# Mixer: two of the six weight-panel residual subtractions per iteration moved from GpSimd to the Vector engine

A Trainium2 kernel in raw Bass, reviewed for correctness before it was run.

## The reference

~~~python
import jax, jax.numpy as jnp
from jax import lax
import numpy as np
D_MODEL = 1024
BATCH = 1
SEQ = 1024
DEPTH = 1
CHUNK = 64
N_MEM = 256
RMS_EPS = 1e-6
ATT_HEADS = 16
ATT_KV_HEADS = 2
ATT_HEAD_DIM = 64
ATT_GROUP = ATT_HEADS // ATT_KV_HEADS
ATT_DIM = ATT_HEADS * ATT_HEAD_DIM
KV_DIM = ATT_KV_HEADS * ATT_HEAD_DIM
ATT_WINDOW = 128
WIN_CHUNKS = ATT_WINDOW // CHUNK
BAND = WIN_CHUNKS * CHUNK
NEG_INF = -1e30
RWKV_HEAD = 64
RWKV_HEADS = D_MODEL // RWKV_HEAD
RWKV_DIM = RWKV_HEADS * RWKV_HEAD
LORA_W = 64
LORA_A = 64
LORA_G = 128
RWKV_SHIFT_SIZES = (RWKV_DIM, RWKV_DIM, RWKV_DIM, LORA_W, LORA_A, LORA_G)
RWKV_SHIFT_DIM = 3 * RWKV_DIM + LORA_W + LORA_A + LORA_G
GN_EPS = 64e-5
IN_SIZES = (ATT_DIM, KV_DIM, KV_DIM, RWKV_SHIFT_DIM, D_MODEL, D_MODEL)
D_IN = ATT_DIM + 2 * KV_DIM + RWKV_SHIFT_DIM + 2 * D_MODEL
X_HEADS = 4
X_HEAD_DIM = D_MODEL // X_HEADS
D_FF = 2816
kernel_name = 'hybrid_swa_sinks_rwkv7_macaron_block'
def _split(z, sizes):
    return jnp.split(z, [int(s) for s in np.cumsum(sizes)[:-1]], axis=-1)
def rmsnorm(x, g):
    xf = x.astype(jnp.float32)
    y = xf * lax.rsqrt(jnp.mean(xf * xf, axis=-1, keepdims=True) + RMS_EPS)
    return (y * g.astype(jnp.float32)).astype(x.dtype)
def swiglu(h, w_gate, w_up, w_down):
    return (jax.nn.silu(h @ w_gate) * (h @ w_up)) @ w_down
def token_shift_mix(z, mu):
    prev = jnp.pad(z, ((0, 0), (1, 0), (0, 0)))[:, :-1]
    return z + (prev - z) * mu
def alibi_slopes(n):
    return 2.0 ** (-8.0 * jnp.arange(1, n + 1, dtype=jnp.float32) / n)
def window_gqa_sinks(q, k, v, sinks):
    b, s, _ = q.shape
    nc = s // CHUNK
    pad = BAND - CHUNK
    qc = q.reshape(b, nc, CHUNK, ATT_KV_HEADS, ATT_GROUP, ATT_HEAD_DIM)
    kp = jnp.pad(k, ((0, 0), (pad, 0), (0, 0))).reshape(b, nc + WIN_CHUNKS - 1, CHUNK, ATT_KV_HEADS, ATT_HEAD_DIM)
    vp = jnp.pad(v, ((0, 0), (pad, 0), (0, 0))).reshape(b, nc + WIN_CHUNKS - 1, CHUNK, ATT_KV_HEADS, ATT_HEAD_DIM)
    kb = jnp.concatenate([kp[:, j:j + nc] for j in range(WIN_CHUNKS)], axis=2)
    vb = jnp.concatenate([vp[:, j:j + nc] for j in range(WIN_CHUNKS)], axis=2)
    scores = jnp.einsum('bcqhgd,bckhd->bchgqk', qc, kb).astype(jnp.float32) * (ATT_HEAD_DIM ** -0.5)
    qi = jnp.arange(CHUNK)[:, None]
    kj = jnp.arange(BAND)[None, :]
    dist = jnp.abs(qi + pad - kj).astype(jnp.float32)
    slopes = alibi_slopes(ATT_HEADS).reshape(ATT_KV_HEADS, ATT_GROUP)
    scores = scores - slopes[:, :, None, None] * dist
    key_pos = jnp.arange(nc)[:, None] * CHUNK + jnp.arange(BAND)[None, :] - pad
    scores = jnp.where((key_pos >= 0)[None, :, None, None, None, :], scores, NEG_INF)
    sink = jnp.broadcast_to(sinks.astype(jnp.float32).reshape(ATT_KV_HEADS, ATT_GROUP, 1, 1),
                            scores.shape[:-1] + (1,))
    probs = jax.nn.softmax(jnp.concatenate([scores, sink], axis=-1), axis=-1)[..., :BAND]
    out = jnp.einsum('bchgqk,bckhd->bcqhgd', probs.astype(v.dtype), vb)
    return out.reshape(b, s, ATT_DIM)
def rwkv7_time_mix(zr, zk, zv, uw, ua, ug, w0, w2, a0, a2, g2, k_k, k_a, r_k, ln_w, ln_b):
    b, s, _ = zr.shape
    f32 = jnp.float32
    def heads(t):
        return t.reshape(b, s, RWKV_HEADS, RWKV_HEAD)
    w_log = -jax.nn.softplus(-(w0 + jnp.tanh(uw) @ w2)) - 0.5
    decay = jnp.exp(-jnp.exp(w_log.astype(f32)))
    a = jax.nn.sigmoid(a0 + ua @ a2)
    g = jax.nn.sigmoid(ug) @ g2
    kk = heads(zk * k_k).astype(f32)
    kk = kk / jnp.maximum(jnp.sqrt(jnp.sum(kk * kk, axis=-1, keepdims=True)), 1e-12)
    k = zk * (1 + (a - 1) * k_a)
    r_h, k_h, v_h = heads(zr), heads(k), heads(zv)
    a_h = heads(a).astype(f32)
    seq_in = tuple(jnp.moveaxis(t.astype(f32), 1, 0)
                   for t in (r_h, heads(decay), k_h, v_h, -kk, kk * a_h))
    def step(state, inp):
        r_t, w_t, k_t, v_t, a_t, b_t = inp
        sa = jnp.einsum('bhvk,bhk->bhv', state, a_t)
        state = state * w_t[:, :, None, :] + sa[..., None] * b_t[:, :, None, :] + v_t[..., None] * k_t[:, :, None, :]
        return state, jnp.einsum('bhvk,bhk->bhv', state, r_t)
    s0 = jnp.zeros((b, RWKV_HEADS, RWKV_HEAD, RWKV_HEAD), f32)
    _, y = lax.scan(step, s0, seq_in)
    y = jnp.moveaxis(y, 0, 1)
    mu = jnp.mean(y, axis=-1, keepdims=True)
    var = jnp.mean(jnp.square(y - mu), axis=-1, keepdims=True)
    y = ((y - mu) * lax.rsqrt(var + GN_EPS)).reshape(b, s, RWKV_DIM)
    y = y * ln_w.astype(f32) + ln_b.astype(f32)
    bonus = jnp.sum((r_h * k_h * r_k).astype(f32), axis=-1, keepdims=True) * v_h.astype(f32)
    y = y + bonus.reshape(b, s, RWKV_DIM)
    return (y * g.astype(f32)).astype(zr.dtype)
def memory_cross_attention(h, m, w_cq, w_ckv, w_co):
    b, s, _ = h.shape
    q = (h @ w_cq).reshape(b, s, X_HEADS, X_HEAD_DIM)
    mk, mv = _split(m @ w_ckv, (D_MODEL, D_MODEL))
    mk = mk.reshape(b, -1, X_HEADS, X_HEAD_DIM)
    mv = mv.reshape(b, -1, X_HEADS, X_HEAD_DIM)
    scores = jnp.einsum('bshd,bmhd->bhsm', q, mk).astype(jnp.float32) * (X_HEAD_DIM ** -0.5)
    probs = jax.nn.softmax(scores, axis=-1)
    out = jnp.einsum('bhsm,bmhd->bshd', probs.astype(mv.dtype), mv).reshape(b, s, D_MODEL)
    return out @ w_co
def setup_inputs(seed: int = 0) -> dict:
    key = jax.random.key(seed)
    ks = jax.random.split(key, 32)
    f32 = jnp.float32
    def nrm(k, shape, scale):
        return jax.random.normal(k, shape, f32) * scale
    def gain(k, shape):
        return 1.0 + nrm(k, shape, 0.02)
    L, D = DEPTH, D_MODEL
    return {
        'x': nrm(ks[0], (BATCH, SEQ, D), 1.0),
        'mem': nrm(ks[1], (BATCH, N_MEM, D), 1.0),
        'ffn1_norm': gain(ks[2], (L, D)),
        'ffn1_w_gate': nrm(ks[3], (L, D, D_FF), D ** -0.5),
        'ffn1_w_up': nrm(ks[4], (L, D, D_FF), D ** -0.5),
        'ffn1_w_down': nrm(ks[5], (L, D_FF, D), D_FF ** -0.5),
        'mix_norm': gain(ks[6], (L, D)),
        'w_in': nrm(ks[7], (L, D, D_IN), D ** -0.5),
        'attn_sinks': nrm(ks[8], (L, ATT_HEADS), 0.5),
        'rwkv_mu': jax.random.uniform(ks[9], (L, RWKV_SHIFT_DIM), f32),
        'rwkv_w0': jax.random.uniform(ks[10], (L, RWKV_DIM), f32, -6.0, 0.0),
        'rwkv_w2': nrm(ks[11], (L, LORA_W, RWKV_DIM), 0.1 * LORA_W ** -0.5),
        'rwkv_a0': nrm(ks[12], (L, RWKV_DIM), 0.1),
        'rwkv_a2': nrm(ks[13], (L, LORA_A, RWKV_DIM), LORA_A ** -0.5),
        'rwkv_g2': nrm(ks[14], (L, LORA_G, RWKV_DIM), LORA_G ** -0.5),
        'rwkv_k_k': 0.85 + nrm(ks[15], (L, RWKV_DIM), 0.05),
        'rwkv_k_a': 1.0 + nrm(ks[16], (L, RWKV_DIM), 0.05),
        'rwkv_r_k': nrm(ks[17], (L, RWKV_HEADS, RWKV_HEAD), 0.1),
        'rwkv_ln_w': gain(ks[18], (L, RWKV_DIM)),
        'rwkv_ln_b': nrm(ks[19], (L, RWKV_DIM), 0.02),
        'w_out': nrm(ks[20], (L, D, D), D ** -0.5),
        'cross_norm': gain(ks[21], (L, D)),
        'mem_norm': gain(ks[22], (L, D)),
        'w_cq': nrm(ks[23], (L, D, D), D ** -0.5),
        'w_ckv': nrm(ks[24], (L, D, 2 * D), D ** -0.5),
        'w_co': nrm(ks[25], (L, D, D), D ** -0.5),
        'ffn2_norm': gain(ks[26], (L, D)),
        'ffn2_w_gate': nrm(ks[27], (L, D, D_FF), D ** -0.5),
        'ffn2_w_up': nrm(ks[28], (L, D, D_FF), D ** -0.5),
        'ffn2_w_down': nrm(ks[29], (L, D_FF, D), D_FF ** -0.5),
        'final_norm': gain(ks[30], (D,)),
    }
def reference(x, mem, ffn1_norm, ffn1_w_gate, ffn1_w_up, ffn1_w_down, mix_norm, w_in, attn_sinks,
              rwkv_mu, rwkv_w0, rwkv_w2, rwkv_a0, rwkv_a2, rwkv_g2, rwkv_k_k, rwkv_k_a, rwkv_r_k,
              rwkv_ln_w, rwkv_ln_b, w_out, cross_norm, mem_norm, w_cq, w_ckv, w_co,
              ffn2_norm, ffn2_w_gate, ffn2_w_up, ffn2_w_down, final_norm):
    for l in range(DEPTH):
        x = x + 0.5 * swiglu(rmsnorm(x, ffn1_norm[l]), ffn1_w_gate[l], ffn1_w_up[l], ffn1_w_down[l])
        h = rmsnorm(x, mix_norm[l])
        q, k, v, z_rwkv, gate_a, gate_b = _split(h @ w_in[l], IN_SIZES)
        zr, zk, zv, uw, ua, ug = _split(token_shift_mix(z_rwkv, rwkv_mu[l]), RWKV_SHIFT_SIZES)
        o_a = window_gqa_sinks(q, k, v, attn_sinks[l])
        o_b = rwkv7_time_mix(zr, zk, zv, uw, ua, ug, rwkv_w0[l], rwkv_w2[l], rwkv_a0[l], rwkv_a2[l],
                             rwkv_g2[l], rwkv_k_k[l], rwkv_k_a[l], rwkv_r_k[l], rwkv_ln_w[l], rwkv_ln_b[l])
        merged = jax.nn.sigmoid(gate_a) * o_a + jax.nn.sigmoid(gate_b) * o_b
        x = x + merged @ w_out[l]
        x = x + memory_cross_attention(rmsnorm(x, cross_norm[l]), rmsnorm(mem, mem_norm[l]),
                                       w_cq[l], w_ckv[l], w_co[l])
        x = x + 0.5 * swiglu(rmsnorm(x, ffn2_norm[l]), ffn2_w_gate[l], ffn2_w_up[l], ffn2_w_down[l])
    return rmsnorm(x, final_norm)
_drawn_inputs = setup_inputs
def setup_inputs(seed=0):
    import zlib
    import numpy as np
    out = dict(_drawn_inputs(seed))
    spreads = {}
    factors = {'ffn1_norm': 5.924,
     'mix_norm': 4.68,
     'attn_sinks': 64.0,
     'rwkv_w2': 27.523,
     'rwkv_a0': 5.778,
     'rwkv_k_k': 22.445,
     'rwkv_k_a': 4.031,
     'rwkv_ln_w': 64.0,
     'rwkv_ln_b': 64.0,
     'cross_norm': 8.0,
     'mem_norm': 8.0,
     'ffn2_norm': 30.035,
     'final_norm': 7.686}
    for name, (base, spread) in spreads.items():
        noise = np.random.default_rng([zlib.crc32(name.encode()), seed]).standard_normal(out[name].shape)
        drawn = base * np.exp(spread * noise) if base else spread * noise
        out[name] = __import__('jax').numpy.asarray(drawn.astype(out[name].dtype))
    for name, factor in factors.items():
        out[name] = (out[name] * factor).astype(out[name].dtype)
    return out
~~~

## The kernel before

This version passed the check below.

Parts that the change does not touch are left out, as marked.

~~~python
import concourse.bass as bass
from concourse import mybir
from contextlib import ExitStack
import numpy as np
F32 = mybir.dt.float32
F32R = mybir.dt.float32r
ACT = mybir.ActivationFunctionType
ALU = mybir.AluOpType
AX = mybir.AxisListType
ds = bass.ds
P = 128
SBUF_WORDS = 53200
BASE_WORDS = 10306
D = 1024
KT = D // P
T = 1024
HALF = 512
NF = 2816 // P
CH = 64
NC = HALF // CH
PAIRS = 8
NMEM = 256
MT = NMEM // P
XH = 4
RMS_EPS = 1e-6
GN_EPS = 64e-5
LEVELS = [2, 4, 8, 16, 32]
C_DECAY = -0.5 * float(np.exp(-0.5))
PAR = ["ffn1_norm", "mix_norm", "cross_norm", "mem_norm", "ffn2_norm", "final_norm", "mu_r", "mu_k", "mu_v",
       "w0", "a0", "k_k", "k_a", "r_k", "ln_w", "ln_b", "sink"]
NPAR = len(PAR)
COLS = {"q": 0, "ak": 1024, "av": 1152, "r": 1280, "k": 2304, "v": 3328, "u": 4352, "ug": 4480, "ga": 4608,
# ... lines 33 to 54 left out
def build(nc, d, out, x_spill, m_spill, h_spill):
    table, where = constants()
    ctx = ExitStack()
    with ctx:
        def sem(name):
            return ctx.enter_context(nc.semaphore(name))
        BASE = BASE_WORDS
        arena = ctx.enter_context(nc.sbuf_tensor("arena", [P, BASE], F32))
        opened = []
        work = [None]
        bank = ctx.enter_context(nc.psum_tensor("bank", [P, 8, 512], F32))
# ... lines 66 to 92 left out
        def open_work(scope):
            work[0] = scope.enter_context(nc.sbuf_tensor(f"work{len(opened)}", [P, SBUF_WORDS - BASE], F32))
# ... lines 95 to 138 left out
        class Norm:
# ... lines 140 to 187 left out
            def subtract_low(self, eng, ops, kt):
                eng.wait_ge(self.high, KT * self.s0 + kt + 1)
                for (high, at, n), (low, _, _) in zip(self.pieces(0), self.pieces(1)):
                    last = ops.tensor_tensor(low[:, kt], self.sq[kt % 2][:, at:at + n], high[:, kt].bitcast(F32),
                                             ALU.subtract)
                last.then_inc(self.low[kt % 2], 1)
            def pe(self, pe):
# ... lines 195 to 236 left out
        def ffn(done, w_gate, w_up, w_down, norm_name):
            GROUPS = NF // 2
# ... lines 239 to 241 left out
            work[0] = scope.enter_context(nc.sbuf_tensor(f"ffn_work{done}", [P, n_f32], F32))
            raw = [open_ffn(KT, P) for _ in range(3)]
            sg = open_ffn(2, T)
            def two_parts(name, *dims):
                return [scope.enter_context(nc.sbuf_tensor(f"{name}_{part}{done}", [P, *dims], F32R))
# ... lines 247 to 255 left out
            def load(sp, g, i):
                dst = raw[i % 3]
                if i < 4:
                    src = (wg, wu)[i % 2][:, :, i // 2 * P:][:, :, ds(g * (2 * P), P)]
# ... lines 260 to 262 left out
            with nc.Block() as block:
# ... lines 264 to 274 left out
                def _(pool):
# ... lines 276 to 281 left out
                    def subtract_low(g, i):
                        pool.wait_ge(s_high, g * 6 + (sp0 + i + 1))
                        nc.gpsimd.tensor_tensor(w[1][:, i], raw[i % 3], w[0][:, i].bitcast(F32),
                                                ALU.subtract).then_inc(s_low, 1)
                    for i in range(3):
                        subtract_low(0, i)
# ... lines 288 to 328 left out
                def _(act):
                    A = nc.scalar.activation
                    def round_high(g, i):
# ... lines 332 to 334 left out
                        else:
                            act.wait_ge(s_down, g * 16 + (d0 + 16))
                        A(w[0][:, i], raw[i % 3], ACT.Copy).then_inc(s_high, 1)
                    def activate(g, f):
                        for n in range(2):
# ... lines 340 to 367 left out
                def _(dve):
                    V = nc.vector
                    nrm.dve(dve)
                    with dve.Fori(0, GROUPS) as g:
                        for u in range(4):
# ... lines 373 to 378 left out
                            V.tensor_tensor(a[1][:, f, tok], sg[:, f, tok], a[0][:, f, tok].bitcast(F32),
                                            ALU.subtract).then_inc(s_al, 1)
                        for v in range(16):
                            n, o = v // 8, v % 8
# ... lines 383 to 402 left out
        THREE = ((0, 0), (0, 1), (1, 0))
        PARTS = ("high", "low")
        scope = ExitStack()
        w_in = panels(d["w_in"])
        KEEP_WORDS = 2 * (CH + T) + (T // CH) * P + 2 * T
        kept = Space(scope.enter_context(nc.sbuf_tensor("mix_kept", [P, KEEP_WORDS], F32)))
        hA = [scope.enter_context(nc.sbuf_tensor(f"mix_h_{part}", [P, KT, HALF], F32R)) for part in PARTS]
        pw = [scope.enter_context(nc.sbuf_tensor(f"mix_panel_{part}", [P, 2, KT, P], F32R)) for part in PARTS]
# ... lines 411 to 415 left out
        def shared():
            own = ExitStack()
            hB = [own.enter_context(nc.sbuf_tensor(f"mix_h2_{part}", [P, KT, HALF], F32R)) for part in PARTS]
            space = Space(own.enter_context(nc.sbuf_tensor("shared_work", [P, free_words - 2 * KT * HALF], F32)))
# ... lines 420 to 422 left out
            vT = space(CH + T)
            raw = space(2, T + 1)
            diff = space(T)
            s_pan = [sem(f"shared_panel_loaded{j}") for j in range(3)]
# ... lines 427 to 432 left out
            LOADS = [2, 2, 1, 1, 1]
            with nc.Block() as block:
# ... lines 435 to 457 left out
                def _(pool):
                    def subtract_panel(j):
                        pool.wait_ge(s_phigh, j + 1)
                        nc.gpsimd.tensor_tensor(pw[1][:, j % 2], panel[j % 3], pw[0][:, j % 2].bitcast(F32),
                                                ALU.subtract).then_inc(s_plow, 1)
                    nc.gpsimd.memset(kd[:, :, 0:CH], 0.0).then_inc(s_pad, 1)
                    nc.gpsimd.memset(vT[:, 0:CH], 0.0).then_inc(s_pad, 1)
                    nc.gpsimd.memset(raw[:, :, 0:1], 0.0).then_inc(s_pad, 1)
                    subtract_panel(0)
                    subtract_panel(1)
                    nrm.pool(pool)
                    for j in range(2, 5):
                        subtract_panel(j)
                @block.tensor
                def _(pe):
                    nrm.pe(pe)
                    for j in range(5):
# ... lines 475 to 477 left out
                        for kt in range(KT):
                            if j == 0:
                                nrm.wait(pe, kt)
                            for n in range(2):
                                for wp, hp in THREE:
                                    last = nc.tensor.matmul(bank[:, 2 * (j % 3) + n, :], pw[wp][:, j % 2, kt],
                                                            h[hp][n][:, kt], start=kt + wp + hp == 0,
                                                            stop=kt == KT - 1 and wp == 1)
# ... lines 486 to 495 left out
                def _(act):
                    def round_panel(j):
                        act.wait_ge(s_pan[j % 3], loaded(j))
                        if j >= 2:
                            act.wait_ge(s_ready, j - 1)
                        nc.scalar.activation(pw[0][:, j % 2], panel[j % 3], ACT.Copy).then_inc(s_phigh, 1)
                    def first_panels(kt):
                        if 3 <= kt < 5:
                            round_panel(kt - 3)
                    nrm.act(act, None, first_panels)
                    dst = [kd[:, 0, CH:], kd[:, 1, CH:], vT[:, CH:], raw[:, 0, 1:], raw[:, 1, 1:]]
                    for j in range(5):
                        act.wait_ge(s_ready, j + 1)
# ... lines 509 to 518 left out
                def _(dve):
                    nrm.dve(dve)
                    dve.wait_ge(s_pad, 3)
                    for j, dst in enumerate([uT, ugT]):
                        dve.wait_ge(s_stored, 4 + j)
                        nc.vector.tensor_sub(diff[:], raw[:, j, 0:T], raw[:, j, 1:T + 1]).then_inc(s_mix, 1)
                        dve.wait_ge(s_mix, 2 * j + 1)
                        nc.vector.scalar_tensor_tensor(out=dst[:], in0=diff[:], scalar=par_u[:, j:j + 1],
                                                       in1=raw[:, j, 1:T + 1], op0=ALU.mult,
                                                       op1=ALU.add).then_inc(s_mix, 1)
                        dve.wait_ge(s_mix, 2 * j + 2)
# ... lines 530 to 539 left out
        def mixer():
            own = ExitStack()
            a = Space(xT.rearrange("p a b -> p (a b)"))
            a2 = Space(own.enter_context(nc.sbuf_tensor("mix_work", [P, free_words], F32)))
            ITER = 2 * PAIRS
            PROJ = ["k", "r", "v", "q", "ga", "gb"]
            NP = len(PROJ)
            UNITS = ITER * NP
            raw = [a(KT, P) for _ in range(2)]
            prob, prob_t = a(NC, P), a(NC, P)
            base, before = ([a(NC, P) for _ in range(2)] for _ in range(2))
# ... lines 551 to 582 left out
            def S(name):
                if name not in sems:
                    sems[name] = own.enter_context(nc.semaphore(name))
# ... lines 586 to 597 left out
            ZB, TB, XB = (F2, F3), (P0, P1), (F0, F1)
            SCORES, FIRST_CHAIN = 8, 4
            SLOTS = SCORES + 4 * len(LEVELS)
            assert SLOTS == FIRST_CHAIN + 3 * NC
            TERMS = 3 * KT
# ... lines 603 to 611 left out
            def col(unit):
                return COLS[PROJ[unit % NP]] + (unit // NP % PAIRS) * P
            with nc.Block() as block:
                @block.sync
                def _(sp):
                    def load(unit):
                        if unit >= UNITS:
                            return
                        if unit >= 2:
                            sp.wait_ge(S("panel_low"), unit - 1)
                        sp.dma_start(raw[unit % 2][:], w_in[:, :, col(unit):col(unit) + P]).then_inc(
                            s_raw[unit % 2], 16)
                    def load_lora(i):
# ... lines 625 to 634 left out
                    def load_second_half():
                        sp.wait_ge(S("proj_ready"), NP * PAIRS)
                        for kt in range(KT):
                            for w in range(2):
# ... lines 639 to 642 left out
                    load_lora(0)
                    for unit in range(2, NP + 2):
                        load(unit)
                    for i in range(ITER + 2):
                        if i + 1 < ITER:
                            load(NP * (i + 1) + 2)
                            load_lora(i + 1)
                            for j in range(3, NP + 2):
                                load(NP * (i + 1) + j)
                        if i == PAIRS - 2:
                            load_second_half()
                        if i > 1:
                            write_merged(i - 2)
                    for j in range(2):
                        sp.wait_ge(s_mw[j], 16 * PAIRS)
                @block.gpsimd
                def _(pool):
                    G = nc.gpsimd
                    def subtract_panel(unit):
                        if unit < UNITS:
                            pool.wait_ge(S("panel_high"), unit + 1)
                            G.tensor_tensor(pw[1][:, unit % 2], raw[unit % 2], pw[0][:, unit % 2].bitcast(F32),
                                            ALU.subtract).then_inc(S("panel_low"), 1)
                    def next_panel(i, j):
                        if i + 1 < ITER:
                            subtract_panel(NP * (i + 1) + j + 2)
                    def prepare(i):
                        p, live, out = i % PAIRS, i < ITER, i > 1
                        if live:
                            pool.wait_ge(S("proj_stored"), NP * i + 3)
                            if i < PAIRS:
                                G.tensor_copy(zsave[:, :, p:p + 1], zraw[:, :, HALF:HALF + 1]).then_inc(
                                    S("edge_copied"), 1)
                            else:
                                G.tensor_copy(zraw[:, :, 0:1], zsave[:, :, p:p + 1]).then_inc(S("edge_copied"), 1)
                            pool.wait_ge(S("edge_copied"), i + 1)
                            if i > 0:
                                pool.wait_ge(S("rk_ready"), i)
                                pool.wait_ge(S("bonus_used"), i)
                                pool.wait_ge(S("v_tok_ready"), i)
                            for j in range(3):
                                G.tensor_tensor(mixed[j][:], zraw[:, j, 0:HALF], zraw[:, j, 1:1 + HALF],
                                                ALU.subtract).then_inc(S("diff_ready"), 1)
                            pool.wait_ge(S("cum_ready"), i + 1)
                            G.tensor_tensor(pex[:], cum[:], ld[:], ALU.subtract).then_inc(
                                S("cum_before_ready"), 1)
                        next_panel(i, 0)
                        if live:
                            pool.wait_ge(S("kk_sums_stored"), i + 1)
                            G.tensor_tensor(root[:], root_in[:], minus_half[:], ALU.pow).then_inc(
                                S("kk_rooted"), 1)
                            pool.wait_ge(S("den_ready"), i + 1)
                            G.tensor_tensor(prob[:], prob[:], den.unsqueeze(2).broadcast_to([P, NC, P]),
                                            ALU.mult).then_inc(S("probs_ready"), 1)
                        next_panel(i, 1)
                        if live:
                            pool.wait_ge(S("decay_ready"), 2 * i + 1)
                            ends = by_chunk(pin)[:, :, CH - 1:CH]
                            G.tensor_copy(pend[i % 2].unsqueeze(2), ends).then_inc(S("ends_ready"), 1)
                            G.tensor_tensor(ar[i % 2][:, :, 2, :], over_chunks(c("stack_ident")),
                                            ends.broadcast_to([P, NC, CH]), ALU.mult).then_inc(S("ends_ready"), 1)
                        next_panel(i, 2)
                        if out:
                            pool.wait_ge(S("var_stored"), i - 1)
                            G.tensor_tensor(root[:], root_in[:], minus_half[:], ALU.pow).then_inc(
                                S("var_rooted"), 1)
                        for j in range(3, NP):
                            next_panel(i, j)
                    def solve(i):
                        pool.wait_ge(S("n_stored"), i + 1)
                        G.tensor_tensor(x_st[:], n_st[:], over_chunks(c("join1")), ALU.mult).then_inc(
                            S("x_joined"), 1)
                        pool.wait_ge(S("x_joined"), i + 1)
                        G.tensor_tensor(x_st[:], x_st[:], over_chunks(c("stack_ident")), ALU.add).then_inc(
                            S("x0_ready"), 1)
                    G.memset(zraw[:, :, 0:1], 0.0).then_inc(s_zero, 1)
                    G.memset(minus_half[:], -0.5).then_inc(s_zero, 1)
                    pool.wait_ge(s_zero, 3)
                    for unit in range(NP + 2):
                        subtract_panel(unit)
                    for i in range(ITER + 2):
                        prepare(i)
                        if i < ITER:
                            solve(i)
                @block.tensor
                def _(pe):
                    mm = nc.tensor.matmul
                    def heads(out, lhs, rhs, start=True, stop=True):
# ... lines 731 to 733 left out
                    def project(unit):
                        if unit >= UNITS:
                            return
                        pe.wait_ge(S("panel_low"), unit + 1)
                        if unit >= 2:
                            pe.wait_ge(S("proj_stored"), unit - 1)
                        for kt in range(KT):
                            if unit == NP * PAIRS:
                                pe.wait_ge(s_half[kt], 32)
                            for wp, hp in THREE:
                                last = mm(bank[:, unit % 2, :], pw[wp][:, unit % 2, kt], hA[hp][:, kt],
                                          start=kt + wp + hp == 0, stop=kt == KT - 1 and wp == 1)
                        last.then_inc(S("proj_ready"), 1)
                    def prepare(i):
                        live, out, more = i < ITER, i > 1, i + 1 < ITER
                        p, g, tok = i % PAIRS, i % PAIRS // 4, slice(i // PAIRS * HALF, (i // PAIRS + 1) * HALF)
                        window = i // PAIRS * NC
                        first = NP * (i + 1)
                        def seen(name, k=1, j=1):
                            pe.wait_ge(S(name), i * k + j)
                        def seen_out(name, k=1, j=1):
                            pe.wait_ge(S(name), (i - 2) * k + j)
                        if live:
                            pe.wait_ge(S("proj_stored"), NP * i + 4)
                            for n in range(NC):
                                at = (window + n) * CH
# ... lines 760 to 826 left out
                    def solve(i):
                        b, live, back = i - 1, i < ITER, 0 < i <= ITER
                        pb = b % PAIRS
                        cur, old = ar[i % 2], ar[b % 2]
# ... lines 831 to 849 left out
                        def score_slot(s):
# ... lines 851 to 861 left out
                            elif s == 3:
                                seen("ends_ready", 2, 2)
                                if i + 1 < ITER:
                                    pe.wait_ge(S("proj_stored"), NP * (i + 2))
                                by_heads(P1, lambda n: b_ch[:, n, :], lambda n: cur[:, n, 2, :],
                                         every).then_inc(S("b_tok_ready"), 1)
# ... lines 868 to 946 left out
                    pe.wait_ge(s_zero, 3)
                    for unit in range(NP):
                        project(unit)
                    for i in range(ITER + 2):
                        prepare(i)
                        if i <= ITER:
                            solve(i)
                @block.scalar
                def _(act):
                    A = nc.scalar.activation
                    def round_panel(unit):
                        if unit < UNITS:
                            act.wait_ge(s_raw[unit % 2], 16 * (unit // 2 + 1))
                            if unit >= 2:
                                act.wait_ge(S("proj_ready"), unit - 1)
                            A(pw[0][:, unit % 2], raw[unit % 2], ACT.Copy).then_inc(S("panel_high"), 1)
                    def store(unit):
                        i, j = unit // NP, unit % NP
                        src = bank[:, unit % 2, :]
                        act.wait_ge(S("proj_ready"), unit + 1)
# ... lines 967 to 979 left out
                    def prepare(i):
                        live, out = i < ITER, i > 1
                        p = i % PAIRS
                        def seen(name, k=1, j=1):
# ... lines 984 to 986 left out
                        def next_unit(j):
                            if i + 1 < ITER:
                                store(NP * (i + 1) + j)
                                round_panel(NP * (i + 1) + j + 2)
                        if out:
                            seen_out("y_ready", NC, NC)
# ... lines 993 to 1035 left out
                    def solve(i):
                        b, live, back = i - 1, i < ITER, 0 < i <= ITER
                        def seen(name):
                            act.wait_ge(S(name), i + 1)
# ... lines 1040 to 1060 left out
                    act.wait_ge(S("halves_ready"), 3)
                    round_panel(0)
                    round_panel(1)
                    for unit in range(NP):
                        store(unit)
                        round_panel(unit + 2)
                    for i in range(ITER + 2):
                        prepare(i)
                        if i <= ITER:
                            solve(i)
                @block.vector
                def _(dve):
                    V = nc.vector
                    steps = [0]
                    def mark(ins):
                        steps[0] += 1
                        ins.then_inc(S("dve_step"), 1)
                        return steps[0]
                    def after(step):
                        dve.wait_ge(S("dve_step"), step)
                    def prepare(i):
                        live, out = i < ITER, i > 1
                        p, b2 = i % PAIRS, i - 2
                        cur = ar[i % 2]
                        def seen(name, k=1, j=1):
                            dve.wait_ge(S(name), i * k + j)
                        def seen_out(name, k=1, j=1):
                            dve.wait_ge(S(name), b2 * k + j)
                        def mix(j, mu):
                            seen("diff_ready", 3, j + 1)
                            V.scalar_tensor_tensor(out=mixed[j][:], in0=mixed[j][:], scalar=par_of(mu, p),
                                                   in1=zraw[:, j, 1:1 + HALF], op0=ALU.mult,
                                                   op1=ALU.add).then_inc(S("mixed"), 1)
                        if live:
                            made = mark(V.tensor_scalar(alibi[:], c("dist"), c("neg_slope")[:, p:p + 1], None, ALU.mult))
                            seen("att_scores_ready")
                            after(made)
                            made = mark(V.scalar_tensor_tensor(out=prob[:], in0=two(F2), scalar=0.125,
                                                               in1=over_chunks(alibi), op0=ALU.mult, op1=ALU.add))
                            if i < PAIRS:
                                after(made)
                                made = mark(V.memset(prob[:, 0, 0:CH], -1e30))
                            mix(0, "mu_k")
                            after(made)
                            made = mark(V.tensor_reduce(mx[:], prob[:], AX.X, ALU.max))
                            after(made)
                            made = mark(V.tensor_scalar(mx[:], mx[:], par_of("sink", p), None, ALU.max))
                            after(made)
                            V.tensor_tensor(prob[:], prob[:], mx.unsqueeze(2).broadcast_to([P, NC, P]),
                                            ALU.subtract).then_inc(S("att_shifted"), 1)
                            seen("ld_ready")
                            V.tensor_tensor_scan(cum[:], c("keep"), ld[:], 0.0, ALU.mult,
                                                 ALU.add).then_inc(S("cum_ready"), 1)
                            mix(1, "mu_r")
                            mix(2, "mu_v")
                            seen("att_exp_done", 2, 2)
                            made = mark(V.tensor_reduce(den[:], prob[:], AX.X, ALU.add))
                            after(made)
                            made = mark(V.tensor_add(den[:], den[:], es[:]))
                            after(made)
                            V.reciprocal(den[:], den[:]).then_inc(S("den_ready"), 1)
                            seen("lora_stored")
                            k_a = mark(V.tensor_scalar(t2[:], av[:], 1.0, half[:, 2, p:p + 1], ALU.subtract, ALU.mult))
                            after(k_a)
                            seen("mixed", 3, 3)
                            kp_made = mark(V.scalar_tensor_tensor(out=kp[:], in0=t2[:], scalar=1.0, in1=km[:],
                                                                  op0=ALU.add, op1=ALU.mult))
                            seen("kk_summed")
                            V.tensor_scalar(root_in[:], bank[:, F1, 0:8].rearrange("p (a b) -> p a b", a=4), 1e-24,
                                            None, ALU.max).then_inc(S("kk_sums_stored"), 1)
                            seen("decay_ready", 2, 2)
                            after(kp_made)
                            V.tensor_tensor(k_ch, by_chunk(kp), by_chunk(pinv), ALU.mult).then_inc(
                                S("rows_ready"), 1)
                            seen("kk_rooted")
                            V.tensor_copy(spread, root[:].unsqueeze(3).broadcast_to([P, 4, 2, CH])).then_inc(
                                S("kk_spread"), 1)
                            V.tensor_tensor(cur[:, :, 1, :], by_chunk(rm), by_chunk(pin), ALU.mult).then_inc(
                                S("rows_ready"), 1)
                            V.scalar_tensor_tensor(out=t1[:], in0=rm[:], scalar=par_of("r_k", p), in1=kp[:],
                                                   op0=ALU.mult, op1=ALU.mult).then_inc(S("rk_ready"), 1)
                            seen("kk_unscaled")
                            seen("kk_scale_ready")
                            kk_made = mark(V.tensor_tensor(kk[:], bank[:, F1, :], kk[:], ALU.mult))
                            after(kk_made)
                            made = mark(V.scalar_tensor_tensor(out=t2[:], in0=av[:], scalar=1.0, in1=kk[:],
                                                               op0=ALU.add, op1=ALU.mult))
                            seen("exclusive_ready")
                            V.scalar_tensor_tensor(out=cur[:, :, 0, :], in0=by_chunk(kk), scalar=-1.0,
                                                   in1=by_chunk(pex), op0=ALU.mult, op1=ALU.mult).then_inc(
                                                       S("rows_ready"), 1)
                            after(made)
                            V.scalar_tensor_tensor(out=b_ch, in0=by_chunk(t2), scalar=0.5, in1=by_chunk(pinv),
                                                   op0=ALU.mult, op1=ALU.mult).then_inc(S("rows_ready"), 1)
                        if out:
                            seen_out("var_ready")
                            V.tensor_scalar(root_in[:], bank[:, Y, 0:8].rearrange("p (a b) -> p a b", a=4),
                                            1.0 / CH, GN_EPS, ALU.mult, ALU.add).then_inc(S("var_stored"), 1)
                            seen_out("var_rooted")
                            V.tensor_copy(spread, root[:].unsqueeze(3).broadcast_to([P, 4, 2, CH])).then_inc(
                                S("var_spread"), 1)
                        if out:
                            pb = b2 % PAIRS
                            seen_out("var_scale_ready")
                            seen_out("yc_stored")
                            made = mark(V.tensor_tensor(yc[:], bank[:, Y, :], yc[:], ALU.mult))
                            after(made)
                            seen_out("bonus_ready_ln")
                            made = mark(V.scalar_tensor_tensor(out=yc[:], in0=yc[:], scalar=par_of("ln_w", pb),
                                                               in1=bonus[b2 % 2][:], op0=ALU.mult, op1=ALU.add))
                            after(made)
                            made = mark(V.tensor_mul(yc[:], yc[:], g_out[b2 % 2][:]))
                            after(made)
                            if b2 >= 2:
                                dve.wait_ge(s_mw[b2 % 2], 16 * (b2 // 2))
                            V.tensor_add(mrg[b2 % 2][:], yc[:], oa[b2 % 2][:]).then_inc(S("merged_ready"), 1)
                        if live:
# ... lines 1178 to 1180 left out
                            V.scalar_tensor_tensor(out=oa[i % 2][:], in0=ga_t[:], scalar=1.0, in1=bank[:, F0, :],
                                                   op0=ALU.add, op1=ALU.mult).then_inc(S("oa_ready"), 1)
                            dve.wait_ge(S("proj_stored"), NP * i + 6)
                            seen("g_stored")
                            V.scalar_tensor_tensor(out=g_out[i % 2][:], in0=gb_t[:], scalar=1.0, in1=g_raw[:],
# ... lines 1186 to 1189 left out
                    def solve(i):
                        b, live, back = i - 1, i < ITER, 0 < i <= ITER
                        pb = b % PAIRS
                        base_new, before_new, xt_new = base[i % 2], before[i % 2], xt[i % 2]
# ... lines 1194 to 1256 left out
                    dve.wait_ge(S("halves_ready"), 3)
                    for i in range(ITER + 2):
                        prepare(i)
                        if i <= ITER:
                            solve(i)
            with nc.Block() as block:
# ... lines 1263 to 1309 left out
        def cross():
# ... lines 1311 to 1313 left out
            work[0] = scope.enter_context(nc.sbuf_tensor("cross_work", [P, f32_words], F32))
            def two_parts(name, *dims):
                return [scope.enter_context(nc.sbuf_tensor(f"{name}_{part}", [P, *dims], F32R))
                        for part in ("high", "low")]
            src = two_parts("source", KT, T)
            pw = two_parts("panel", 2, KT, P)
            r = Region(after_x)
            oT = r(KT, T)
            raw = [r(KT, P) for _ in range(2)]
            kT, v_all = r(2 * XH, NMEM), r(MT, D)
            rm_ = Region(r.at)
# ... lines 1325 to 1338 left out
            s_pan = [sem(f"cross_panel_loaded{j}") for j in range(2)]
            s_whigh, s_wlow, s_ready = sem("panel_high"), sem("panel_low"), sem("panel_products_ready")
            s_shigh, s_slow, s_padd = sem("source_high"), sem("source_low"), sem("project_added")
            w_out, w_co, wq, wkv = panels(d["w_out"]), panels(d["w_co"]), panels(d["w_cq"]), panels(d["w_ckv"])
            def flat(t):
                return t.rearrange("p a b -> p (a b)")
            def load(sp, slot, view):
                sp.dma_start(raw[slot][:], view).then_inc(s_pan[slot], 16)
            def round_high(act, slot, k, pair):
                act.wait_ge(s_pan[slot], pair * 16 + 16)
                if not (isinstance(k, int) and k < 2):
                    act.wait_ge(s_ready, k - 1)
                nc.scalar.activation(pw[0][:, slot], raw[slot][:], ACT.Copy).then_inc(s_whigh, 1)
            def subtract_low(pool, slot, k):
                pool.wait_ge(s_whigh, k + 1)
                nc.gpsimd.tensor_tensor(pw[1][:, slot], raw[slot][:], pw[0][:, slot].bitcast(F32),
                                        ALU.subtract).then_inc(s_wlow, 1)
            def round_source(act, n, kt):
                nc.scalar.activation(src[0][:, kt], oT[:, kt], ACT.Copy).then_inc(s_shigh, 1)
            def subtract_source(pool, n, kt):
                pool.wait_ge(s_shigh, KT * n + kt + 1)
                nc.gpsimd.tensor_tensor(src[1][:, kt], oT[:, kt], src[0][:, kt].bitcast(F32),
                                        ALU.subtract).then_inc(s_slow, 1)
            EARLY = 2 * (XH - 1)
            THREE = ((0, 0), (0, 1), (1, 0))
# ... lines 1364 to 1439 left out
            def project(done, w):
                k0 = 16 * done
                with nc.Block() as block:
# ... lines 1443 to 1468 left out
                    def _(pe):
                        for o in range(KT):
# ... lines 1471 to 1473 left out
                            for kt in range(KT):
                                if o == 0:
                                    pe.wait_ge(s_slow, KT * done + kt + 1)
                                for n in range(2):
                                    for wp, hp in THREE:
                                        last = nc.tensor.matmul(bank[:, 2 * (o % 4) + n, :], pw[wp][:, o % 2, kt],
                                                                src[hp][:, kt, n * HALF:(n + 1) * HALF],
                                                                start=kt + wp + hp == 0,
# ... lines 1482 to 1502 left out
            with nc.Block() as block:
# ... lines 1504 to 1513 left out
                def _(pe):
                    mm = nc.tensor.matmul
                    def project_q(i, t, first):
                        pe.wait_ge(s_wlow, i * 2 + (KT + t + 1))
                        for kt in range(KT):
                            if first:
                                nx.wait(pe, kt if t == 0 else KT - 1)
                            for n in range(2):
                                for wp, hp in THREE:
                                    last = mm(bank[:, 4 + 2 * t + n, :], pw[wp][:, t, kt],
                                              src[hp][:, kt, n * HALF:(n + 1) * HALF], start=kt + wp + hp == 0,
                                              stop=kt == KT - 1 and wp == 1)
# ... lines 1526 to 1571 left out
                def _(act):
                    A = nc.scalar.activation
# ... lines 1574 to 1603 left out
                def _(dve):
                    V = nc.vector
                    dve.sem_inc(s_os, 2)
                    nx.dve(dve, squared_before=True)
                    with dve.Fori(0, XH) as i:
# ... lines 1609 to 1616 left out
                        V.tensor_tensor(prob[:], sc, mx[:].unsqueeze(2).broadcast_to([P, 8, NMEM]),
                                        ALU.subtract).then_inc(s_sh, 1)
                        dve.wait_ge(s_exp, i + 1)
                        link(V.tensor_reduce(den[:], prob[:], AX.X, ALU.add))
# ... lines 1621 to 1633 left out
def kernel(**inputs):
# ... lines 1635 to 1657 left out
    d = {n: nc.dram_tensor(n, v.shape, mybir.dt.from_np(v.dtype), kind="ExternalInput").ap()
         for n, v in arrays.items()}
    out = nc.dram_tensor("out", (T, D), F32, kind="ExternalOutput").ap()
    x_spill = nc.dram_tensor("x_spill", (P, KT * T), F32, kind="Internal").ap()
    m_spill = nc.dram_tensor("m_spill", (P, KT * T), F32, kind="Internal").ap()
    h_spill = nc.dram_tensor("h_spill", (2, P, KT * HALF), F32, kind="Internal").ap()
# ... lines 1664 to 1667 left out
~~~

## The change

In the mixer, each weight panel is split into a rounded high part and a residual low part. The residual subtraction for all six panels of the next iteration ran on GpSimd, between steps of the attention and kk chains that other engines wait for. The change gives the first two panels of each iteration (`j` = 0 and 1) to the Vector engine, placed after `den_ready` and after `rk_ready`. GpSimd can then reach `kk_rooted`, `probs_ready` and `ends_ready` sooner. Both engines keep counting finished panels on the same semaphore `panel_low`, and the Vector engine waits for the earlier count before it adds its own.

~~~diff
--- before.py
+++ after.py
@@ -685,17 +685,15 @@
                                                 ALU.subtract).then_inc(S("diff_ready"), 1)
                             pool.wait_ge(S("cum_ready"), i + 1)
                             G.tensor_tensor(pex[:], cum[:], ld[:], ALU.subtract).then_inc(
                                 S("cum_before_ready"), 1)
-                        next_panel(i, 0)
                         if live:
                             pool.wait_ge(S("kk_sums_stored"), i + 1)
                             G.tensor_tensor(root[:], root_in[:], minus_half[:], ALU.pow).then_inc(
                                 S("kk_rooted"), 1)
                             pool.wait_ge(S("den_ready"), i + 1)
                             G.tensor_tensor(prob[:], prob[:], den.unsqueeze(2).broadcast_to([P, NC, P]),
                                             ALU.mult).then_inc(S("probs_ready"), 1)
-                        next_panel(i, 1)
                         if live:
                             pool.wait_ge(S("decay_ready"), 2 * i + 1)
                             ends = by_chunk(pin)[:, :, CH - 1:CH]
                             G.tensor_copy(pend[i % 2].unsqueeze(2), ends).then_inc(S("ends_ready"), 1)
@@ -1090,8 +1088,15 @@
                             seen("diff_ready", 3, j + 1)
                             V.scalar_tensor_tensor(out=mixed[j][:], in0=mixed[j][:], scalar=par_of(mu, p),
                                                    in1=zraw[:, j, 1:1 + HALF], op0=ALU.mult,
                                                    op1=ALU.add).then_inc(S("mixed"), 1)
+                        def subtract_panel(j):
+                            unit = NP * (i + 1) + j + 2
+                            if i + 1 < ITER:
+                                dve.wait_ge(S("panel_high"), unit + 1)
+                                dve.wait_ge(S("panel_low"), unit)
+                                V.tensor_tensor(pw[1][:, unit % 2], raw[unit % 2], pw[0][:, unit % 2].bitcast(F32),
+                                                ALU.subtract).then_inc(S("panel_low"), 1)
                         if live:
                             made = mark(V.tensor_scalar(alibi[:], c("dist"), c("neg_slope")[:, p:p + 1], None, ALU.mult))
                             seen("att_scores_ready")
                             after(made)
@@ -1118,8 +1123,9 @@
                             after(made)
                             made = mark(V.tensor_add(den[:], den[:], es[:]))
                             after(made)
                             V.reciprocal(den[:], den[:]).then_inc(S("den_ready"), 1)
+                            subtract_panel(0)
                             seen("lora_stored")
                             k_a = mark(V.tensor_scalar(t2[:], av[:], 1.0, half[:, 2, p:p + 1], ALU.subtract, ALU.mult))
                             after(k_a)
                             seen("mixed", 3, 3)
@@ -1138,8 +1144,9 @@
                             V.tensor_tensor(cur[:, :, 1, :], by_chunk(rm), by_chunk(pin), ALU.mult).then_inc(
                                 S("rows_ready"), 1)
                             V.scalar_tensor_tensor(out=t1[:], in0=rm[:], scalar=par_of("r_k", p), in1=kp[:],
                                                    op0=ALU.mult, op1=ALU.mult).then_inc(S("rk_ready"), 1)
+                            subtract_panel(1)
                             seen("kk_unscaled")
                             seen("kk_scale_ready")
                             kk_made = mark(V.tensor_tensor(kk[:], bank[:, F1, :], kk[:], ALU.mult))
                             after(kk_made)
~~~

## The check

The check is the build for the chip, then a run in the instruction-level simulator with its race detector on. The run must end, and the outputs must be finite and agree with the reference within bounds. The ways it can end:

A. it passes
B. a data race: two accesses to the same memory (SBUF, PSUM or DRAM) that nothing orders, a PSUM bank conflict among them
C. a semaphore race: a wait that different increments can meet, or an increment or clear that is not ordered with a wait and can change what the wait sees
D. deadlock or hang: instructions wait on each other for ever, whether the build finds the cycle, the simulator stops, or the run times out
E. NaN or inf turns up in an output or on the way
F. wrong values: finite, but they differ from the reference by more than the check allows
G. a read of memory that was never written or still holds another tile's data, or an access out of bounds
H. the build refuses the kernel: no space, an operand or instruction that the hardware rules do not allow, or a check of the builder such as low-precision accumulation
I. the chip stops the program with an error

## The review, before the run

**Coverage of units.** With `NP` = 6, GpSimd's prologue subtracts units 0..7. For i = 0, the Vector engine takes `NP * (i + 1) + j + 2` = 8 and 9, and GpSimd takes 10..13. For i = 1 the split is 14, 15 and 16..19. `if i + 1 < ITER` stops both sides in the last iteration, and the GpSimd helper still tests `unit < UNITS`. No unit is lost or doubled, and totals match.

**Data of the moved subtraction.** `dve.wait_ge(S("panel_high"), unit + 1)` orders the read of `pw[0]`. It also orders the read of `raw[unit % 2]`, because ACT waited on `s_raw` first. ACT's `act.wait_ge(S("proj_ready"), unit - 1)` shows that PE has finished with `pw[1][:, unit % 2]` from unit - 2. The previous writer of that slot is covered by the wait on `panel_low`. Shapes and the F32R output equal the old instruction, and the FFN already writes F32R from the Vector engine. Both inputs span all partitions from 0. Safe.

**GpSimd to Vector handover.** Unit 14 waits for `panel_low` >= 14, so GpSimd's 10..13 are counted first. Unit 8 waits for 8. Ordered.

**Vector to GpSimd handover.** GpSimd's unit 10 waits only for `pool.wait_ge(S("panel_high"), unit + 1)`, that is 11. ACT raises that count after `proj_ready` >= 9, which is PE finishing unit 8. PE's unit 8 waited for `panel_low` >= 9. This chain proves that unit 8 was subtracted and says nothing about unit 9. GpSimd's other waits before that point include `cum_ready`, `kk_sums_stored`, `den_ready` and `decay_ready`. All shown producers of these come before the Vector engine's `subtract_panel(1)` or do not depend on it.

Numerically, `panel_low` can stand at 9 with the Vector engine's unit 9 and GpSimd's unit 10 both outstanding. Either increment makes it 10. PE's `project(9)` waits for exactly 10 before reading `pw[1][:, 1]`. SP's `load(11)` waits for 10 before overwriting `raw[1]`. GpSimd finishing first would release both while the Vector engine is still reading `raw[1]` and writing `pw[1][:, 1]`.

In the old code one engine made all increments in order, so the count was unambiguous. The same gap recurs in each of the 15 iterations that prepare a next one: units 9/10, 15/16, and so on. A projection of 24 matmuls may lie between in time, but timing is not an ordering. A hidden wait on ACT before rounding unit 10, or on PE before `project(8)`, could close it. It would need a Vector event later than `subtract_panel(1)`. The shown later ones include the third and fourth `rows_ready`, the variance steps and `oa_ready`; none of these looks like an input to an early projection.

**Deadlock.** `subtract_panel(0)` now sits behind `att_exp_done`, so ACT must do the attention exponentials before storing unit 8. Previously GpSimd's wait for `den_ready` stood behind unit 8 and before unit 9. `subtract_panel(1)` now also needs `decay_ready` at 2i + 2. The ACT order is not shown, but the old GpSimd order already put most of these dependencies ahead of the later units. A cycle is possible and not likely.

**Numerics, space, bounds.** There is no new buffer and no changed arithmetic. `raw` and `pw` resolve to the mixer's own objects, and `i` is bound by `prepare(i)`.

**Least trust:** GpSimd's `next_panel(i, 2)`, which adds to `panel_low` without waiting for the Vector engine's second panel. A wait for `panel_low` >= unit there, or a separate semaphore per engine, would close it.

Chances: A 13%, B 5%, C 71%, D 8%, E 0.5%, F 1%, G 0.5%, H 0.5%, I 0.5%.

Forecast: C

## The result

The version failed with a semaphore race.

~~~text
SemaphoreRace: Pool (I-1882) increments semaphore 155:panel_low from 10 to 11 and is not ordered after SP (I-1569)'s wait for it >= 10, which can be met by DVE (I-16016) (incremented it to 10) and also by this update: on hardware the wait may pass after either.
~~~

## The repair

A later version passed the same check. Against the failing version:

~~~diff
--- before.py
+++ after.py
@@ -655,18 +655,20 @@
                             write_merged(i - 2)
                     for j in range(2):
                         sp.wait_ge(s_mw[j], 16 * PAIRS)
                 @block.gpsimd
                 def _(pool):
                     G = nc.gpsimd
                     def subtract_panel(unit):
                         if unit < UNITS:
                             pool.wait_ge(S("panel_high"), unit + 1)
+                            if unit >= NP + 2 and unit % NP == 4:
+                                pool.wait_ge(S("panel_low"), unit)
                             G.tensor_tensor(pw[1][:, unit % 2], raw[unit % 2], pw[0][:, unit % 2].bitcast(F32),
                                             ALU.subtract).then_inc(S("panel_low"), 1)
                     def next_panel(i, j):
                         if i + 1 < ITER:
                             subtract_panel(NP * (i + 1) + j + 2)
                     def prepare(i):
                         p, live, out = i % PAIRS, i < ITER, i > 1
                         if live:
                             pool.wait_ge(S("proj_stored"), NP * i + 3)
~~~

## Why

The fault is that two engines count on one semaphore and only one handover between them is ordered. GpSimd's prologue subtracts units 0 to 7, which brings `panel_low` to 8. In trip i = 0 the Vector engine takes units 8 and 9 through `unit = NP * (i + 1) + j + 2`. GpSimd continues with unit 10 in `next_panel(i, 2)`.

The Vector engine waits for the count before its own panel with `dve.wait_ge(S("panel_low"), unit)`, so its turn comes after GpSimd's. GpSimd's `subtract_panel` waits only for `pool.wait_ge(S("panel_high"), unit + 1)`, which is 11 for unit 10.

That wait reaches back only part of the way. ACT rounds unit 10 after `act.wait_ge(S("proj_ready"), unit - 1)`, that is 9, so after PE has projected unit 8. PE's `project(8)` waited for `panel_low` >= 9. The chain proves that unit 8 was subtracted and proves nothing about unit 9.

So at the value 9 two increments can be outstanding: the Vector engine's for unit 9 and GpSimd's for unit 10. Either one makes the count 10. The message fits these numbers:

- SP's wait for >= 10 is `sp.wait_ge(S("panel_low"), unit - 1)` in `load(11)`.
- The DVE increment to 10 is unit 9.
- The Pool increment from 10 to 11 is unit 10.

In the simulated run the Vector engine came first. The checker objects because nothing forces that order.

The wait in `load(11)` protects `raw[1]`, which the Vector engine reads for unit 9 and which unit 11 will overwrite. A count of 10 reached through unit 10 says nothing about that read. PE's `project(9)` waits for the same value 10 before it reads `pw[1][:, 1]`, so by the code shown it has the same ambiguity. The message names only SP, so whether the checker would also report PE was not seen.

The repair adds one guarded wait on GpSimd: `if unit >= NP + 2 and unit % NP == 4:` followed by `pool.wait_ge(S("panel_low"), unit)`. The guard selects units 10, 16, 22 and so on, which are GpSimd's first panel of each iteration after the Vector engine's two. Unit 4 of the prologue is left out by the first condition, since GpSimd made all the counts before it.

Unit 10 now waits until the count is 10, and only unit 9 can bring it there. GpSimd's increment can then only make 11, so a wait for 10 again means that unit 9 is finished. Units 11 to 13 follow on the same engine, and the Vector engine's existing wait covers the return at unit 14.

This cures the fault: it restores one fixed order of increments, so each count again names one panel. Both added lines belong to it and the diff holds nothing else. The wait also adds no cycle, as the passing run shows. On GpSimd it stands after `kk_rooted`, `probs_ready` and the `ends_ready` increments, and the Vector engine's second panel needs `kk_rooted`, which is earlier in GpSimd's code. The repaired version passed the whole check.

The evidence does not settle how often GpSimd would get ahead in time, or whether the move still gains speed with the added wait.

## On a chip

By the code, harm on a chip is possible: if GpSimd's unit 10 finishes first, SP may start overwriting `raw[1]` while the Vector engine still reads it, and PE may project unit 9 with an old low part in `pw[1][:, 1]`. The Trainium skill, "Trainium Architecture — The Big Picture", says that engines run in parallel and are ordered only through semaphores, so nothing else would hold them apart. Whether the timing would ever come out that way, and how large the error would be, was not run.

## The review in hindsight

The review was right in cause and letter. The deciding step was to follow GpSimd's `panel_high` wait back through ACT and PE and see where it stopped: "This chain proves that unit 8 was subtracted and says nothing about unit 9."

It then put numbers on it. `panel_low` at 9 has two outstanding increments, and the waits for 10 are `project(9)` and `load(11)`. The tool named the second of these, with the same value and the same two engines.

The review kept open whether another wait might close the gap; the run showed that none does. Its suggested remedy, "A wait for `panel_low` >= unit there", is the wait that the repair added. Its deadlock suspicion was not what stopped this version, and it was rated low. No real flaw shows.

## What to carry to other kernels

When work that counts on one semaphore is moved to a second engine, check the handover in both directions. Here the new engine waited for the old one's count, but the old engine did not wait on its return.
Take each wait value and list every increment that could supply it; if increments from two engines can be outstanding at once and either can meet the wait, the count no longer says which piece is finished.
Follow an indirect wait back with real unit numbers, since it may prove the piece before the one that matters. In this kernel a wait for the previous count at the unguarded change of engine made the count mean one thing again; elsewhere, recheck every wait value after such a repair, and check that the new wait closes no cycle.
